# Block combining differential attention and sparse attention, with output projection

A Trainium2 kernel in Tile, and a series of changes to it. Each change is traced through the code, then its result is given.

Phase one normalises `x`, splits it and the weights into high and low `F32R` halves, and projects queries, keys, values and gates on TensorE, parking most results in DRAM tiles. Phase two walks eight query tiles: `cmp_branch` scores compressed blocks, `nsa_softmax` and `nsa_values` run the window and selected branches into one PSUM tile `O`, and `out_proj` adds the result to `x` in `xa_d`. Phase three runs differential attention over the same tiles in descending order, normalises each head and projects it into `out`. ScalarE does exponentials and copies, VectorE reductions and fused multiply-adds, GPSIMD elementwise work on SBUF. Tile places every semaphore and hands out pool slots by tag, so what must hold is that the pools fit in SBUF and that no wait for a slot closes on itself.

## The inputs

The reference program's inputs, by name, type and shape:

~~~text
x: float32 [1, 1024, 1024]
norm_g: float32 [1, 1024]
w_in: float32 [1, 1024, 3864]
diff_q_norm_g: float32 [1, 64]
diff_k_norm_g: float32 [1, 64]
diff_lambda_q1: float32 [1, 64]
diff_lambda_k1: float32 [1, 64]
diff_lambda_q2: float32 [1, 64]
diff_lambda_k2: float32 [1, 64]
diff_subln_g: float32 [1, 128]
nsa_q_norm_g: float32 [1, 64]
nsa_k_norm_g: float32 [1, 3, 64]
cmp_pos: float32 [1, 2, 32, 64]
cmp_w1: float32 [1, 2, 2048, 256]
cmp_b1: float32 [1, 2, 256]
cmp_w2: float32 [1, 2, 256, 64]
w_out: float32 [1, 1024, 1024]
~~~

## The kernel

This version passes the check below.

~~~python
from contextlib import ExitStack
import concourse.bass as bass
import concourse.tile as tile
from concourse import mybir
from concourse.masks import make_identity
from concourse._compat import with_exitstack
F32 = mybir.dt.float32
F32R = mybir.dt.float32r
AF = mybir.ActivationFunctionType
ALU = mybir.AluOpType
AX = mybir.AxisListType
PSUM = bass.MemoryType.PSUM
DRAM = bass.MemoryType.DRAM
T = 1024
NT = 8
EPS = 1e-6
BIG = 1e30
LAM_INIT = 0.8 - 0.6
NSA_SLOPE = [2.0 ** -(h + 1) for h in range(8)]
DIFF_SLOPE = [2.0 ** -(2 * (h + 1)) for h in range(4)]
C_DQ, C_DK, C_DV, C_DZ, C_NQ, C_NKV, C_NZ, C_NG = 0, 512, 1024, 1536, 2048, 2560, 3328, 3840
@with_exitstack
def block_kernel(ctx: ExitStack, tc: tile.TileContext, x, norm_g, w_in, dq_g, dk_g, lq1, lk1, lq2, lk2,
                 sub_g, nq_g, nk_g, cmp_pos, cmp_w1, cmp_b1, cmp_w2, w_out, out):
    nc = tc.nc
    x = x[0]
    out = out[0]
    w_in = w_in[0]
    w_out = w_out[0]
    const = ctx.enter_context(tc.tile_pool(name="const", bufs=1))
    small = ctx.enter_context(tc.tile_pool(name="small", bufs=4))
    dram = ctx.enter_context(tc.tile_pool(name="dram", bufs=1, space=DRAM))
    psS = ctx.enter_context(tc.tile_pool(name="psS", bufs=2, space=PSUM))
    psT = ctx.enter_context(tc.tile_pool(name="psT", bufs=2, space=PSUM))
    psA = ctx.enter_context(tc.tile_pool(name="psA", bufs=2, space=PSUM))
    def bcast(src, n):
        return bass.AP(tensor=src.tensor, offset=src.offset, ap=[[0, 128], [1, n]])
    def S_tile():
        return psS.tile([128, 1024], F32, tag="S", name="S")
    def T_tile():
        return psT.tile([128, 512], F32, tag="T", name="Tp")
    def A_tile():
        return psA.tile([128, 512], F32, tag="A", name="A")
    ident = const.tile([128, 128], F32, name="ident")
    make_identity(nc, ident)
    neghalf = const.tile([128, 16], F32, name="neghalf")
    nc.gpsimd.memset(neghalf, -0.5)
    gains = const.tile([128, 6], F32, name="gains")
    G_NQ, G_KC, G_KS, G_KW, G_DQ, G_DK = (gains[:, i:i + 1] for i in range(6))
    nfac = const.tile([128, 8], F32, name="nfac")
    dfac = const.tile([128, 8], F32, name="dfac")
    for h in range(8):
        nc.gpsimd.memset(nfac[:, h:h + 1], 0.125 / NSA_SLOPE[h])
        nc.gpsimd.memset(dfac[:, h:h + 1], 0.125 / DIFF_SLOPE[h // 2])
    CM = const.tile([128, 120], F32, name="CM")
    nc.gpsimd.memset(CM, 0.0)
    nc.gpsimd.affine_select(CM, CM, pattern=[[-16, 120]], compare_op=ALU.is_ge, fill=-BIG, base=16 * 56 - 31,
                            channel_multiplier=1)
    rowok = const.tile([128, 1], F32, name="rowok")
    nc.gpsimd.memset(rowok, 1.0)
    nc.gpsimd.affine_select(rowok, rowok, pattern=[[0, 1]], compare_op=ALU.is_ge, fill=0.0, base=-31,
                            channel_multiplier=1)
    bonus = const.tile([128, 4, 16], F32, name="bonus")
    nc.gpsimd.memset(bonus, 0.0)
    for i in range(4):
        for half in range(2):
            b = bonus[64 * half:64 * half + 64, i]
            blk = 2 * (i + 4) + half
            if blk < 15:
                nc.gpsimd.memset(b[:, blk + 1:16], -1.0)
            nc.gpsimd.memset(b[:, blk - 1:blk + 1], 1000.0)
            nc.gpsimd.memset(b[:, 0:1], 1000.0)
    q_d = {n: dram.tile([NT, 64, 8, 128], F32, name=f"{n}_d") for n in ("nq", "dq")}
    kh_d = {n: dram.tile([nb, 128, T], F32R, name=f"{n}h_d") for n, nb in (("nk", 2), ("dk", 4))}
    kl_d = {n: dram.tile([nb, 128, T], F32R, name=f"{n}l_d") for n, nb in (("nk", 2), ("dk", 4))}
    kv_d = dram.tile([2, 128, T], F32, name="kv_d")
    v_d = dram.tile([128, 2, NT, 128], F32, name="v_d")
    dv_d = dram.tile([NT, 128, 512], F32, name="dv_d")
    dz_d = dram.tile([NT, 128, 512], F32, name="dz_d")
    nz_d = dram.tile([128, 4, T], F32, name="nz_d")
    xa_d = dram.tile([NT, 128, 1024], F32, name="xa_d")
    neglam = const.tile([128, 1], F32, name="neglam")
    sub_b = const.tile([128, 128], F32, name="sub_b")
    def load_gains(i, src, n):
        for j in range(2):
            nc.sync.dma_start(gains[64 * j:64 * j + 64, i:i + n], bass.AP(tensor=src.tensor, offset=src.offset,
                                                                          ap=[[1, 64], [64, n]]))
    def load_consts(xp):
        nc.sync.dma_start(sub_b, bcast(sub_g, 128))
        for i, src in ((0, nq_g), (4, dq_g), (5, dk_g)):
            load_gains(i, src, 1)
        lamv = xp.tile([128, 4, 64], F32, name="lamv")
        for i, s in enumerate((lq1, lk1, lq2, lk2)):
            nc.sync.dma_start(lamv[:, i], bcast(s, 64))
        lprod = xp.tile([128, 2, 64], F32, name="lprod")
        nc.vector.tensor_tensor(lprod, lamv[:, 0:4:2], lamv[:, 1:4:2], op=ALU.mult)
        lsum = const.tile([128, 2], F32, name="lsum")
        nc.vector.tensor_reduce(lsum, lprod, axis=AX.X, op=ALU.add)
        nc.scalar.activation(lsum, lsum, AF.Exp)
        nc.vector.tensor_scalar(neglam, lsum[:, 1:2], lsum[:, 0:1], -LAM_INIT, op0=ALU.subtract, op1=ALU.add)
    kcbd = const.tile([128, 128], F32, name="kcbd")
    nc.vector.memset(kcbd, 0.0)
    vcbd = const.tile([128, 128], F32, name="vcbd")
    gates = const.tile([128, NT, 24], F32, name="gates")
    nc.vector.memset(vcbd, 0.0)
    def rms_heads(pool, ps, n, fac, dup=False):
        qn = pool.tile([128, 512], F32, tag="qn", name="qn", bufs=3)
        w = n * 64
        nc.scalar.activation(qn[:, :w], ps, AF.Square)
        ss = small.tile([128, 8], F32, tag="ss", name="ss")
        nc.vector.tensor_reduce(ss[:, :n], qn[:, :w].rearrange("p (n d) -> p n d", d=64), axis=AX.X, op=ALU.add)
        nc.vector.tensor_scalar(ss[:, :n], ss[:, :n], 1.0 / 64, EPS, op0=ALU.mult, op1=ALU.add)
        r = small.tile([128, 8], F32, tag="r", name="r")
        nc.gpsimd.tensor_tensor(r[:, :n], ss[:, :n], neghalf[:, :n], op=ALU.pow)
        if fac is not None:
            nc.vector.tensor_tensor(r[:, :n], r[:, :n], fac[:, :n], op=ALU.mult)
        if dup:
            nc.vector.tensor_tensor(qn[:, :2 * w].rearrange("p (n a d) -> p n a d", a=2, d=64),
                                    ps.rearrange("p (n o d) -> p n o d", d=64, o=1).to_broadcast([128, n, 2, 64]),
                                    r[:, :n, None, None].to_broadcast([128, n, 2, 64]), op=ALU.mult)
        else:
            nc.vector.tensor_tensor(qn[:, :w].rearrange("p (n d) -> p n d", d=64),
                                    ps.rearrange("p (n d) -> p n d", d=64),
                                    r[:, :n, None].to_broadcast([128, n, 64]), op=ALU.mult)
        return qn
    def transposed(src, nb):
        Tp = T_tile()
        for b in range(nb):
            nc.tensor.transpose(Tp[:, 128 * b:128 * b + 128], src[:, 128 * b:128 * b + 128], ident)
        return Tp[:, :nb * 128].rearrange("p (b t) -> p b t", t=128)
    def silu_into(pool, dst, z, n):
        e = pool.tile([128, 512], F32, tag="e", name="e", bufs=2)
        e = e[:, :n]
        nc.scalar.activation(e, z, AF.Exp, scale=-1.0)
        nc.vector.tensor_scalar_add(e, e, 1.0)
        nc.vector.reciprocal(e, e)
        nc.vector.tensor_tensor(dst, e, z, op=ALU.mult)
    with ExitStack() as p1:
        big = p1.enter_context(tc.tile_pool(name="p1big", bufs=1))
        wA = p1.enter_context(tc.tile_pool(name="p1a", bufs=1))
        wr = p1.enter_context(tc.tile_pool(name="p1r", bufs=4))
        ctxB, ctxS = ExitStack(), ExitStack()
        wB = ctxB.enter_context(tc.tile_pool(name="p1b", bufs=1, side="right"))
        st = ctxS.enter_context(tc.tile_pool(name="p1s", bufs=2))
        xh = big.tile([128, 8, T], F32R, name="xh")
        xl = big.tile([128, 8, T], F32R, name="xl")
        acc_n = [0]
        def acc_tile():
            acc_n[0] += 1
            return A_tile() if acc_n[0] % 2 else S_tile()[:, :512]
        def load_w(wk, c0, c1, extra=None, perm=False, between={}):
            n = c1 - c0
            hi = wk.tile([128, 8, 512], F32R, tag="whi", name="whi")
            lo = wk.tile([128, 8, 512], F32R, tag="wlo", name="wlo")
            for k in range(8):
                for tt in between.get(k, ()):
                    load_x(between["xp"], tt)
                raw = wr.tile([128, 512], F32, tag="raw", name="raw")
                nc.sync.dma_start(raw[:, :n], w_in[128 * k:128 * k + 128, c0:c1])
                m = n
                if extra is not None:
                    m = n + extra[1] - extra[0]
                    nc.sync.dma_start(raw[:, n:m], w_in[128 * k:128 * k + 128, extra[0]:extra[1]])
                h_, l_, r_ = hi[:, k, :m], lo[:, k, :m], raw[:, :m]
                if perm:
                    h_ = h_.rearrange("p (g k d) -> p k g d", g=4, k=2)
                    l_ = l_.rearrange("p (g k d) -> p k g d", g=4, k=2)
                    r_ = r_.rearrange("p (k g d) -> p k g d", g=4, k=2)
                nc.scalar.activation(h_, r_, AF.Copy)
                nc.gpsimd.tensor_tensor(l_, r_, h_.bitcast(F32), op=ALU.subtract)
            return hi, lo
        def mm_tokens(hi, lo, tt, n):
            A = acc_tile()
            t0 = 128 * tt
            for k in range(8):
                a, b = xh[:, k, t0:t0 + 128], xl[:, k, t0:t0 + 128]
                nc.tensor.matmul(A[:, :n], a, hi[:, k, :n], start=(k == 0), stop=False)
                nc.tensor.matmul(A[:, :n], a, lo[:, k, :n], start=False, stop=False)
                nc.tensor.matmul(A[:, :n], b, hi[:, k, :n], start=False, stop=(k == 7))
            return A
        def k_pairs(kn, nb, g, name, b0, tt):
            K3 = transposed(kn, nb)
            kh = st.tile([128, 4, 128], F32R, tag="kh", name="kh")[:, :nb]
            kl = st.tile([128, 4, 128], F32R, tag="kl", name="kl")[:, :nb]
            nc.scalar.activation(kh, K3, AF.Copy, scale=g)
            nc.vector.scalar_tensor_tensor(kl, K3, g, kh.bitcast(F32), op0=ALU.mult, op1=ALU.subtract)
            for t, d in ((kh, kh_d), (kl, kl_d)):
                nc.sync.dma_start(d[name][b0:b0 + nb, :, 128 * tt:128 * tt + 128].rearrange("b p t -> p b t").bitcast(F32),
                                  t.bitcast(F32))
        def load_x(xp, tt):
            xt = xp.tile([128, T], F32, tag="xt", name="xt", bufs=5)
            nc.sync.dma_start(xt, x[128 * tt:128 * tt + 128])
            if tt == 0:
                nc.sync.dma_start(ng_b, bcast(norm_g, 1024))
            xs = xp.tile([128, T], F32, tag="xs", name="xs", bufs=1)
            ss = small.tile([128, 1], F32, tag="xss", name="xss")
            nc.scalar.activation(xs, xt, AF.Square, accum_out=ss)
            nc.vector.tensor_scalar(ss, ss, 1.0 / T, EPS, op0=ALU.mult, op1=ALU.add)
            r = small.tile([128, 1], F32, tag="xr", name="xr")
            nc.gpsimd.tensor_tensor(r, ss, neghalf[:, :1], op=ALU.pow)
            nc.vector.scalar_tensor_tensor(xt, xt, r, ng_b, op0=ALU.mult, op1=ALU.mult)
            t0 = 128 * tt
            for hf in range(2):
                X3 = transposed(xt[:, 512 * hf:512 * hf + 512], 4)
                k = slice(4 * hf, 4 * hf + 4)
                nc.scalar.activation(xh[:, k, t0:t0 + 128], X3, AF.Copy)
                nc.vector.tensor_tensor(xl[:, k, t0:t0 + 128], X3, xh[:, k, t0:t0 + 128].bitcast(F32), op=ALU.subtract)
        with ExitStack() as pc:
            xp = pc.enter_context(tc.tile_pool(name="xp", bufs=1))
            ng_b = xp.tile([128, 1024], F32, name="ng_b")
            load_x(xp, 0)
            w_c0 = load_w(wB, C_NKV, C_NKV + 384, between={"xp": xp, 3: (1,), 5: (2,), 7: (3,)})
            load_gains(1, nk_g, 3)
            for tt in range(NT):
                if tt + 4 < NT:
                    load_x(xp, tt + 4)
                if tt == 6:
                    load_consts(xp)
                t0 = 128 * tt
                if tt == 3:
                    w_c1 = load_w(wA, C_NKV + 384, C_NKV + 768, extra=(C_NG, C_NG + 24))
                A = mm_tokens(*w_c0, tt, 384)
                raw = st.tile([128, 512], F32, tag="qn", name="kvraw", bufs=3)
                nc.scalar.activation(raw[:, :256], A[:, :256], AF.Copy)
                kn = rms_heads(st, A[:, 256:384], 2, None)
                kvt = st.tile([128, 4, 128], F32, tag="z", name="kvt")[:, :2]
                nc.vector.tensor_copy(kvt, transposed(raw, 2))
                nc.sync.dma_start(kv_d[:, :, t0:t0 + 128].rearrange("b p t -> p b t"), kvt)
                k_pairs(kn, 1, G_KS, "nk", 0, tt)
        w_nq = load_w(wB, C_NQ, C_NQ + 512)
        for tt in range(NT):
            A = mm_tokens(*w_c1, tt, 408)
            v = st.tile([128, 2, 128], F32, tag="z", name="v")
            nc.scalar.activation(v[:, 0], A[:, 0:128], AF.Copy)
            nc.scalar.activation(v[:, 1], A[:, 256:384], AF.Copy)
            nc.sync.dma_start(v_d[:, :, tt], v)
            nc.scalar.activation(gates[:, tt], A[:, 384:408], AF.Exp, scale=-1.0)
            nc.vector.tensor_scalar_add(gates[:, tt], gates[:, tt], 1.0)
            nc.vector.reciprocal(gates[:, tt], gates[:, tt])
            kn = rms_heads(st, A[:, 128:256], 2, None)
            k_pairs(kn, 1, G_KW, "nk", 1, tt)
        def q_chunk(w, fac, g, dst, cmp_parts=False):
            for tt in range(NT):
                if cmp_parts:
                    if tt == 0:
                        flats = [cmp_flat(0), cmp_flat(1)]
                    if tt in (1, 4):
                        hT = cmp_hidden(tt // 4, flats[tt // 4])
                    if tt in (3, 6):
                        cmp_out(tt // 6, hT)
                qn = rms_heads(st, mm_tokens(*w, tt, 512), 8, fac)
                qT = st.tile([128, 4, 128], F32, tag="z", name="qT")
                nc.scalar.activation(qT, transposed(qn, 4), AF.Copy, scale=g)
                for a in range(2):
                    nc.sync.dma_start(dst[tt].rearrange("d (b a) t -> a d b t", a=2)[a], qT[64 * a:64 * a + 64])
        w_nz = load_w(wA, C_NZ, C_NZ + 512, perm=True)
        cctx = ExitStack()
        cp = cctx.enter_context(tc.tile_pool(name="cmp", bufs=1))
        pos_sb = cp.tile([128, 2, 16], F32, name="pos_sb")
        b1_sb = cp.tile([128, 2, 2], F32, name="b1_sb")
        w2_sb = cp.tile([128, 2, 2, 64], F32, name="w2_sb")
        with nc.allow_non_contiguous_dma(reason="small"):
            for i in range(2):
                nc.sync.dma_start(pos_sb[:, i], cmp_pos[0, i].rearrange("(a h) d -> (h d) a", h=2))
                nc.sync.dma_start(b1_sb[:, i], cmp_b1[0, i].rearrange("(a p) -> p a", p=128))
                nc.sync.dma_start(w2_sb[:, i], cmp_w2[0, i].rearrange("(a p) d -> p a d", p=128))
        def cmp_flat(i):
            flat = cp.tile([128, 16, 2, 64], F32, tag="flat", name="flat", bufs=2)
            nc.vector.memset(flat[:, :, :, 63:64], 0.0)
            for j in range(2):
                kvT = cp.tile([128, T], F32, tag="kvT", name="kvT")
                for half in range(2):
                    P = slice(64 * half, 64 * half + 64)
                    nc.sync.dma_start(kvT[P], kv_d[i, 64 * j:64 * j + 64])
                    base = kvT[P, half:half + 1]
                    src = bass.AP(tensor=base.tensor, offset=base.offset, ap=[list(base.ap[0]), [2, 16], [16, 63]])
                    nc.vector.tensor_tensor(flat[P, :, j, 0:63], src,
                                            pos_sb[P, i, :, None].to_broadcast([64, 16, 63]), op=ALU.add)
            return flat
        def cmp_hidden(i, flat):
            S = S_tile()
            for q2 in range(8):
                w1 = cp.tile([128, 2, 256], F32, tag="w1", name="w1", bufs=4)
                nc.sync.dma_start(w1, cmp_w1[0, i, 256 * q2:256 * q2 + 256].rearrange("(a p) n -> p a n", p=128))
                for a in range(2):
                    l2 = 2 * q2 + a
                    for nh in range(2):
                        nc.tensor.matmul(S[:, 512 * nh:512 * nh + 128], w1[:, a, 128 * nh:128 * nh + 128],
                                         flat[:, l2].rearrange("p k c -> p (k c)"), start=(l2 == 0), stop=(l2 == 15))
            z = cp.tile([128, 2, 128], F32, tag="cz", name="cz")
            for nh in range(2):
                nc.vector.tensor_scalar_add(z[:, nh], S[:, 512 * nh:512 * nh + 128], b1_sb[:, i, nh:nh + 1])
            hT = cp.tile([128, 2, 128], F32, tag="hT", name="hT")
            silu_into(st, hT.rearrange("p a c -> p (a c)"), z.rearrange("p a c -> p (a c)"), 256)
            return hT
        def cmp_out(i, hT):
            A = T_tile()
            for nh in range(2):
                nc.tensor.matmul(A[:, :64], hT[:, nh], w2_sb[:, i, nh], start=(nh == 0), stop=(nh == 1))
            if i == 0:
                kn = rms_heads(st, A[:, :64], 1, None, dup=True)
                K3 = transposed(kn, 1)[:, 0]
                for j in range(2):
                    P = slice(64 * j, 64 * j + 64)
                    nc.vector.tensor_scalar_mul(kcbd[P, P], K3[P, P], G_KC[P])
            else:
                for j in range(2):
                    nc.vector.tensor_copy(vcbd[64 * j:64 * j + 64, 64 * j:64 * j + 64], A[64 * j:64 * j + 64, :64])
        q_chunk(w_nq, nfac, G_NQ, q_d["nq"], cmp_parts=True)
        cctx.close()
        hi, lo = w_nz
        w_dk = load_w(wB, C_DK, C_DK + 512)
        for th in range(2):
            for g in range(4):
                A = acc_tile()
                for k in range(8):
                    a, b = hi[:, k, 128 * g:128 * g + 128], lo[:, k, 128 * g:128 * g + 128]
                    m = slice(512 * th, 512 * th + 512)
                    nc.tensor.matmul(A, a, xh[:, k, m], start=(k == 0), stop=False)
                    nc.tensor.matmul(A, a, xl[:, k, m], start=False, stop=False)
                    nc.tensor.matmul(A, b, xh[:, k, m], start=False, stop=(k == 7))
                zt = st.tile([128, 512], F32, tag="z", name="zt")
                silu_into(st, zt, A, 512)
                nc.sync.dma_start(nz_d[:, g, 512 * th:512 * th + 512], zt)
        w_dq = load_w(wA, C_DQ, C_DQ + 512)
        for tt in range(NT):
            kn = rms_heads(st, mm_tokens(*w_dk, tt, 512), 8, None)
            k_pairs(kn, 4, G_DK, "dk", 0, tt)
        w_dz = load_w(wB, C_DZ, C_DZ + 512)
        q_chunk(w_dq, dfac, G_DQ, q_d["dq"])
        w_dv = load_w(wA, C_DV, C_DV + 512)
        for tt in range(NT):
            A = mm_tokens(*w_dz, tt, 512)
            zt = st.tile([128, 512], F32, tag="z", name="zt")
            silu_into(st, zt, A, 512)
            z3 = zt.rearrange("p (h d) -> p h d", h=4)
            nc.vector.tensor_tensor(z3, z3, sub_b[:, None, :].to_broadcast([128, 4, 128]), op=ALU.mult)
            nc.sync.dma_start(dz_d[tt], zt)
        ctxS.close()
        ctxB.close()
        sh = ctx.enter_context(tc.tile_pool(name="attn", bufs=2, side="right"))
        D = sh.tile([128, 1024], F32, name="D", bufs=1)
        nc.gpsimd.iota(D, pattern=[[1, 1024]], base=-896, channel_multiplier=-1, allow_small_or_imprecise_dtypes=True)
        nc.gpsimd.affine_select(D, D, pattern=[[-1, 1024]], compare_op=ALU.is_ge, fill=-BIG, base=896,
                                channel_multiplier=1)
        W = sh.tile([128, 640], F32, name="W", bufs=1)
        nc.gpsimd.iota(W, pattern=[[1, 640]], base=-512, channel_multiplier=-1, allow_small_or_imprecise_dtypes=True)
        nc.gpsimd.affine_select(W, W, pattern=[[-1, 640]], compare_op=ALU.is_ge, fill=-BIG, base=512,
                                channel_multiplier=1)
        nc.gpsimd.affine_select(W, W, pattern=[[1, 640]], compare_op=ALU.is_gt, fill=-BIG, base=0,
                                channel_multiplier=-1)
        def q_stack(src):
            q = sh.tile([128, 8, 128], F32, tag="q", name="q", bufs=1)
            for a in range(2):
                nc.sync.dma_start(q[64 * a:64 * a + 64], src)
            QH = sh.tile([128, 8, 128], F32R, tag="QH", name="QH")
            QL = sh.tile([128, 8, 128], F32R, tag="QL", name="QL")
            nc.scalar.activation(QH, q, AF.Copy)
            nc.gpsimd.tensor_tensor(QL, q, QH.bitcast(F32), op=ALU.subtract)
            return QH, QL
        def k_load(dst, name, m, n=T):
            b, a = divmod(m, 2)
            for i, d in enumerate((kl_d, kh_d) if a else (kh_d, kl_d)):
                nc.sync.dma_start(dst[64 * i:64 * i + 64].bitcast(F32), d[name][b, 64 * a:64 * a + 64].bitcast(F32))
        def P_tile():
            return sh.tile([128, 1024], F32, tag="P", name="P", bufs=8)
        def softmax_pair(QH, QL, heads, slopes, Ks, w0, biases, n, ssums, Ps):
            if n <= 512:
                S = S_tile()
                S = S[:, :512], S[:, 512:]
            else:
                S = S_tile(), S_tile()
            o = 128 if n == 640 else 0
            parts = [(c, min(c // 512 * 512 + 512, o + max(n, 256))) for c in range(o, o + n, 512 - o)][:2]
            for a in range(2):
                for c0, c1 in parts:
                    for Q in (QH, QL):
                        nc.tensor.matmul(S[a][:, c0:c1], Q[:, heads[a]], Ks[a][:, w0 + c0 - o:w0 + c1 - o],
                                         start=Q is QH, stop=Q is QL)
            for a in range(2):
                nm = small.tile([128, 1], F32, tag="nm", name="nm", bufs=8)
                nc.vector.tensor_tensor_reduce(out=Ps[a][:, :n], in0=S[a][:, o:o + n], in1=biases[a], scale=-slopes[a],
                                               scalar=3e38, op0=ALU.add, op1=ALU.min, accum_out=nm)
                nc.scalar.activation(Ps[a][:, :n], Ps[a][:, :n], AF.Exp, scale=-1.0, bias=nm, accum_out=ssums[a])
        def load_w_out(pool, raws, k0):
            woh = pool.tile([128, 4, 1024], F32R, name="woh")
            wol = pool.tile([128, 4, 1024], F32R, name="wol")
            for k in range(4):
                for nh in range(2):
                    c = slice(512 * nh, 512 * nh + 512)
                    raw = raws.tile([128, 512], F32, tag="wraw", name="wraw", bufs=2)
                    if k0 == 0:
                        nc.sync.dma_start(raw, w_out[128 * k:128 * k + 128, c])
                    else:
                        for j in range(2):
                            r0 = 512 + 256 * j + 64 * k
                            nc.sync.dma_start(raw[64 * j:64 * j + 64], w_out[r0:r0 + 64, c])
                    nc.scalar.activation(woh[:, k, c], raw, AF.Copy)
                    eng = nc.vector if k0 else nc.gpsimd
                    eng.tensor_tensor(wol[:, k, c], raw, woh[:, k, c].bitcast(F32), op=ALU.subtract)
            return woh, wol
        def out_proj(pool, ch, cl, wo, src, dst, xbufs):
            woh, wol = wo
            xt = pool.tile([128, 1024], F32, tag="xt", name="xt", bufs=xbufs)
            nc.sync.dma_start(xt, src)
            for nh in range(2):
                A = A_tile()
                c = slice(512 * nh, 512 * nh + 512)
                for k in range(4):
                    nc.tensor.matmul(A, ch[:, k], woh[:, k, c], start=(k == 0), stop=False)
                    nc.tensor.matmul(A, ch[:, k], wol[:, k, c], start=False, stop=False)
                    nc.tensor.matmul(A, cl[:, k], woh[:, k, c], start=False, stop=(k == 3))
                nc.vector.tensor_tensor(xt[:, c], A, xt[:, c], op=ALU.add)
                nc.sync.dma_start(dst[:, c], xt[:, c])
        evac_n = [0]
        def evac(Tp, n=512, every=3):
            pT = sh.tile([128, 512], F32, tag="pT", name="pT", bufs=4)
            evac_n[0] += 1
            if evac_n[0] % every == 0:
                nc.vector.tensor_copy(pT[:, :n], Tp[:, :n])
            else:
                nc.scalar.activation(pT[:, :n], Tp[:, :n], AF.Copy)
            return pT
        nctx = ExitStack()
        cmpp = nctx.enter_context(tc.tile_pool(name="cmpp", bufs=1, side="right"))
        nkp = nctx.enter_context(tc.tile_pool(name="nkp", bufs=1, side="right"))
        nsaK = nkp.tile([128, 4, T], F32R, name="nsaK")
        def cmp_branch(qt):
            t0 = 128 * qt
            rep = None
            QH, QL = q_first if qt == 0 else q_stack(q_d["nq"][qt])
            qp = cmpp.tile([128, 4, 128], F32, tag="qp", name="qp", bufs=2)
            for j in range(2):
                nc.sync.dma_start(qp[64 * j:64 * j + 64], q_d["nq"][qt][:, 4 * j:4 * j + 4])
            nzt = cmpp.tile([128, 4, 128], F32, tag="nzt", name="nzt", bufs=2)
            after = nc.sync.dma_start(nzt, nz_d[:, :, t0:t0 + 128])
            if 4 <= qt:
                with tc.issue_after(after.ins):
                    k_load(pools["dkA"][:, qt - 4], "dk", qt - 4)
            gate = gates[:, qt].rearrange("p (b k g) -> p b g k", b=3, k=2)
            C = A_tile()
            C4 = C.rearrange("p (g k c) -> p g k c", g=4, k=2)
            u = cmpp.tile([128, 4, 2, 64], F32, tag="u", name="u", bufs=1)
            nm = small.tile([128, 4, 2], F32, tag="cnm", name="cnm")
            for g in range(4):
                nc.tensor.matmul(C[:, 128 * g:128 * g + 128], qp[:, g], kcbd, start=True, stop=True)
            for g in range(4):
                for j in range(2):
                    nc.vector.tensor_tensor_reduce(out=u[:, g, j], in0=C4[:, g, j],
                                                   in1=CM[:, 56 - 8 * qt:120 - 8 * qt],
                                                   scale=-NSA_SLOPE[4 * j + g], scalar=3e38, op0=ALU.add, op1=ALU.min,
                                                   accum_out=nm[:, g, j:j + 1])
            nc.vector.tensor_tensor(u, u, nm[:, :, :, None].to_broadcast([128, 4, 2, 64]), op=ALU.subtract)
            pc = cmpp.tile([128, 4, 2, 64], F32, tag="pc", name="pc", bufs=1)
            nc.scalar.activation(pc, u, AF.Exp, scale=-1.0)
            cs = small.tile([128, 4, 2], F32, tag="cs", name="cs")
            nc.vector.tensor_reduce(cs, pc, axis=AX.X, op=ALU.add)
            nc.vector.reciprocal(cs, cs)
            if qt == 0:
                nc.vector.tensor_scalar_mul(cs, cs, rowok)
            cg = small.tile([128, 4, 2], F32, tag="cg", name="cg")
            if qt >= 4:
                nc.vector.tensor_tensor(pc, pc, cs[:, :, :, None].to_broadcast([128, 4, 2, 64]), op=ALU.mult)
                nc.vector.tensor_copy(cg, gate[:, 0])
            else:
                nc.vector.tensor_tensor(cg, cs, gate[:, 0], op=ALU.mult)
            pg = cmpp.tile([128, 4, 2, 64], F32, tag="pg", name="pg", bufs=1)
            nc.gpsimd.tensor_tensor(pg, pc, cg[:, :, :, None].to_broadcast([128, 4, 2, 64]), op=ALU.mult)
            if qt >= 4:
                pk = small.tile([128, 2, 64], F32, tag="pk", name="pk", bufs=2)
                nc.vector.tensor_reduce(pk, pc.rearrange("p g k c -> p k c g"), axis=AX.X, op=ALU.add)
                sc = small.tile([128, 2, 16], F32, tag="sc", name="sc", bufs=2)
                pk4 = pk.rearrange("p k (j r) -> p k j r", r=4)
                nc.vector.tensor_reduce(sc, pk4, axis=AX.X, op=ALU.add)
                nc.vector.tensor_tensor(sc[:, :, 1:16], sc[:, :, 1:16], pk4[:, :, 0:15, 3], op=ALU.add)
                nc.vector.tensor_tensor(sc, sc, bonus[:, qt - 4][:, None, :].to_broadcast([128, 2, 16]), op=ALU.add)
                rep = small.tile([128, 2, 16], F32, tag="rep", name="rep", bufs=2)
                for j in range(2):
                    m8 = small.tile([128, 8], F32, tag="m8", name="m8")
                    nc.vector.max(m8, sc[:, j])
                    nc.vector.match_replace(rep[:, j], in_to_replace=m8, in_values=sc[:, j], imm_value=-1e9)
                nc.vector.tensor_tensor(rep, rep, sc, op=ALU.is_equal)
            return QH, QL, nzt, gate, pg, rep
        def nsa_span(qt, br):
            k0 = max(0, qt - 4) if br == 1 else 0
            return k0, 128 * (qt + 1 - k0)
        def nsa_softmax(qt, br, gp, QH, QL, gate, rep):
            t0 = 128 * qt
            k0, n = nsa_span(qt, br)
            w0 = 128 * k0
            if br == 1:
                biases = [W[:, 640 - n:640]] * 2
            elif qt < 4:
                biases = [D[:, 896 - t0:1024]] * 2
            else:
                biases = sel_bias(qt, rep, gp)
            ssum = small.tile([128, 2, 2], F32, tag="ssum", name="ssum")
            Ps = {}
            for g2 in range(2):
                for j in range(2):
                    Ps[g2, j] = P_tile() if br == 0 or qt == 0 else pools["w"].tile([128, 640], F32, tag="Pw", name="Pw", bufs=8)
                g = 2 * gp + g2
                softmax_pair(QH, QL, (g, 4 + g), (NSA_SLOPE[g], NSA_SLOPE[4 + g]),
                             [nsaK[:, 2 * br + j] for j in range(2)], w0, biases, n,
                             [ssum[:, g2, j:j + 1] for j in range(2)], [Ps[g2, j] for j in range(2)])
            nc.vector.reciprocal(ssum, ssum)
            nc.vector.tensor_tensor(ssum, ssum, gate[:, 2 if br else 1, 2 * gp:2 * gp + 2], op=ALU.mult)
            for g2 in range(2):
                for j in range(2):
                    P = Ps[g2, j]
                    nc.gpsimd.tensor_scalar(P[:, :n], P[:, :n], ssum[:, g2, j:j + 1], 1.0, op0=ALU.mult, op1=ALU.mult)
            return Ps
        sel = {}
        def sel_bias(qt, rep, gp):
            if gp == 0:
                t0, nb = 128 * qt, 2 * (qt + 1)
                n = 64 * nb
                sel[qt] = []
                for j in range(2):
                    bs = pools["w"].tile([128, 1024], F32, tag="bs", name="bs", bufs=2)
                    nc.vector.scalar_tensor_tensor(
                        bs[:, :n].rearrange("p (b r) -> p b r", r=64),
                        rep[:, j, :nb, None].to_broadcast([128, nb, 64]), -BIG,
                        D[:, 896 - t0:1024].rearrange("p (b r) -> p b r", r=64), op0=ALU.mult, op1=ALU.add)
                    sel[qt].append(bs[:, :n])
            return sel[qt]
        def nsa_values(qt, br, gp, Ps, O):
            k0, n = nsa_span(qt, br)
            for kt in range(n // 128):
                Tp = T_tile()
                for j in range(2):
                    for g2 in range(2):
                        c = 256 * j + 128 * g2
                        nc.tensor.transpose(Tp[:, c:c + 128], Ps[g2, j][:, 128 * kt:128 * kt + 128], ident)
                pT = evac(Tp, 512, 3)
                last = br == 0 and gp == 1 and kt == n // 128 - 1
                for j in range(2):
                    nc.tensor.matmul(O[64 * j:64 * j + 64, 256 * gp:256 * gp + 256],
                                     vsw[:, br, k0 + kt, 64 * j:64 * j + 64], pT[:, 256 * j:256 * j + 256],
                                     start=False, stop=last)
        q_first = q_stack(q_d["nq"][0])
        for m in (2, 3, 0, 1):
            k_load(nsaK[:, m], "nk", m)
        pools, early = {}, {}
        for tt in range(NT):
            if tt == 5:
                nxt = cmp_branch(0)
            if tt == 6:
                for gp in range(2):
                    early[0, 1, gp] = nsa_softmax(0, 1, gp, nxt[0], nxt[1], nxt[3], nxt[5])
            A = mm_tokens(*w_dv, tt, 512)
            v = wr.tile([128, 512], F32, tag="raw", name="v")
            nc.scalar.activation(v, A, AF.Copy)
            nc.sync.dma_start(dv_d[tt], v)
    kA = ctx.enter_context(tc.tile_pool(name="dkA", bufs=1))
    pools["dkA"] = kA.tile([128, 4, T], F32R, name="dkA")
    with ExitStack() as p2:
        pools["w"] = p2.enter_context(tc.tile_pool(name="p2w", bufs=1))
        keep = p2.enter_context(tc.tile_pool(name="p2k", bufs=1))
        st = p2.enter_context(tc.tile_pool(name="p2s", bufs=2))
        vsw = keep.tile([128, 2, NT, 128], F32, name="vsw")
        nc.sync.dma_start(vsw, v_d)
        wo_n = load_w_out(keep, st, 4)
        pending = None
        for qt in range(NT):
            t0 = 128 * qt
            QH, QL, nzt, gate, pg, rep = nxt
            Tp = A_tile()
            for g in range(4):
                nc.tensor.transpose(Tp[:, 128 * g:128 * g + 128], pg[:, g].rearrange("p k c -> p (k c)"), ident)
            pT = pools["w"].tile([128, 512], F32, tag="pcT", name="pcT", bufs=1)
            nc.scalar.activation(pT, Tp, AF.Copy)
            O = A_tile()
            nc.tensor.matmul(O, vcbd, pT, start=True, stop=False)
            if qt + 1 < NT:
                nxt = cmp_branch(qt + 1)
            for br in (1, 0):
                for gp in range(2):
                    Ps = early.pop((qt, br, gp), None) or nsa_softmax(qt, br, gp, QH, QL, gate, rep)
                    nsa_values(qt, br, gp, Ps, O)
            if pending:
                out_proj(*pending)
            nc.vector.tensor_tensor(nzt, O.rearrange("p (g q) -> p g q", g=4), nzt, op=ALU.mult)
            ch = st.tile([128, 4, 128], F32R, tag="ch", name="ch")
            cl = st.tile([128, 4, 128], F32R, tag="cl", name="cl")
            nc.scalar.activation(ch, nzt, AF.Copy)
            nc.gpsimd.tensor_tensor(cl, nzt, ch.bitcast(F32), op=ALU.subtract)
            pending = (st, ch, cl, wo_n, x[t0:t0 + 128], xa_d[qt], 1)
        O_first = A_tile()
        out_proj(*pending)
    nctx.close()
    with ExitStack() as p3:
        kp = p3.enter_context(tc.tile_pool(name="p3k", bufs=1))
        p2p = p3.enter_context(tc.tile_pool(name="p3p", bufs=1))
        big = p3.enter_context(tc.tile_pool(name="p3big", bufs=1))
        st = p3.enter_context(tc.tile_pool(name="p3s", bufs=1))
        right = p3.enter_context(tc.tile_pool(name="p3r", bufs=1, side="right"))
        dv = right.tile([128, NT, 512], F32, name="dv")
        dkB = kp.tile([128, 4, T], F32R, name="dkB")
        for tt in range(NT):
            nc.sync.dma_start(dv[:, tt], dv_d[tt])
        for m in range(4):
            k_load(dkB[:, m], "dk", 4 + m)
        wo_d = load_w_out(big, st, 0)
        def loads(qt):
            Q = q_stack(q_d["dq"][qt])
            gz = st.tile([128, 512], F32, tag="gz", name="gz")
            nc.sync.dma_start(gz, dz_d[qt])
            return *Q, gz
        def finish(sq, qt):
            T3 = transposed(sq, 4)
            ch = st.tile([128, 4, 128], F32R, tag="ch", name="ch", bufs=2)
            cl = st.tile([128, 4, 128], F32R, tag="cl", name="cl", bufs=2)
            nc.scalar.activation(ch, T3, AF.Copy)
            nc.vector.tensor_tensor(cl, T3, ch.bitcast(F32), op=ALU.subtract)
            out_proj(st, ch, cl, wo_d, xa_d[qt], out[128 * qt:128 * qt + 128], 2)
        post = None
        order = (7, 6, 5, 4, 3, 2, 1, 0)
        nxt = loads(order[0])
        for i, qt in enumerate(order):
            t0 = 128 * qt
            n = t0 + 128
            QH, QL, gz = nxt
            if i + 1 < NT:
                nxt = loads(order[i + 1])
            O = A_tile() if i else O_first
            for h in range(4):
                ssum = small.tile([128, 2], F32, tag="dsum", name="dsum")
                P0, P1 = (p2p.tile([128, 1024], F32, tag="P2", name="P2", bufs=7) if h >= 2 and i else P_tile() for m in range(2))
                softmax_pair(QH, QL, (2 * h, 2 * h + 1), [DIFF_SLOPE[h]] * 2,
                             [(pools["dkA"] if h < 2 else dkB)[:, 2 * (h % 2) + m] for m in range(2)], 0,
                             [D[:, 896 - t0:1024]] * 2, n, [ssum[:, m:m + 1] for m in range(2)], (P0, P1))
                nc.vector.reciprocal(ssum, ssum)
                nc.gpsimd.tensor_scalar(P1[:, :n], P1[:, :n], ssum[:, 1:2], neglam, op0=ALU.mult, op1=ALU.mult)
                nc.vector.scalar_tensor_tensor(P0[:, :n], P0[:, :n], ssum[:, 0:1], P1[:, :n],
                                               op0=ALU.mult, op1=ALU.add)
                for k4 in range(0, qt + 1, 4):
                    kn = min(4, qt + 1 - k4)
                    Tp = T_tile()
                    for k in range(kn):
                        nc.tensor.transpose(Tp[:, 128 * k:128 * k + 128], P0[:, 128 * (k4 + k):128 * (k4 + k) + 128], ident)
                    pT = evac(Tp, 128 * kn, 4 if qt > 4 else 2)
                    for k in range(kn):
                        kt = k4 + k
                        nc.tensor.matmul(O[:, 128 * h:128 * h + 128], pT[:, 128 * k:128 * k + 128],
                                         dv[:, kt, 128 * h:128 * h + 128], start=(kt == 0), stop=(kt == qt))
            if post:
                finish(*post)
            sq = st.tile([128, 512], F32, tag="sq", name="sq", bufs=2)
            nc.scalar.activation(sq, O, AF.Square)
            ss = small.tile([128, 4], F32, tag="oss", name="oss")
            nc.vector.tensor_reduce(ss, sq.rearrange("p (h d) -> p h d", h=4), axis=AX.X, op=ALU.add)
            nc.vector.tensor_scalar(ss, ss, 1.0 / 128, EPS, op0=ALU.mult, op1=ALU.add)
            r = small.tile([128, 4], F32, tag="orr", name="orr")
            nc.gpsimd.tensor_tensor(r, ss, neghalf[:, :4], op=ALU.pow)
            nc.vector.tensor_scalar_mul(r, r, 1.0 - LAM_INIT)
            nc.vector.tensor_tensor(sq.rearrange("p (h d) -> p h d", h=4), O.rearrange("p (h d) -> p h d", h=4),
                                    r[:, :, None].to_broadcast([128, 4, 128]), op=ALU.mult)
            nc.gpsimd.tensor_tensor(sq, sq, gz, op=ALU.mult)
            post = (sq, qt)
        finish(*post)
_INS = ['x', 'norm_g', 'w_in', 'diff_q_norm_g', 'diff_k_norm_g', 'diff_lambda_q1', 'diff_lambda_k1',
        'diff_lambda_q2', 'diff_lambda_k2', 'diff_subln_g', 'nsa_q_norm_g', 'nsa_k_norm_g',
        'cmp_pos', 'cmp_w1', 'cmp_b1', 'cmp_w2', 'w_out']
def kernel(**inputs):
    import numpy as np
    import concourse.bacc as bacc
    from concourse.bass_utils import run_bass_kernel_spmd
    nc = bacc.Bacc("TRN2", target_bir_lowering=False, num_devices=1)
    arrays, args = {}, []
    for name in _INS:
        a = np.ascontiguousarray(inputs[name])
        arrays[f"in_{name}_dram"] = a
        args.append(nc.dram_tensor(f"in_{name}_dram", a.shape, mybir.dt.from_np(a.dtype), kind="ExternalInput").ap())
    args.append(nc.dram_tensor("out_0_dram", (1, T, 1024), F32, kind="ExternalOutput").ap())
    with tile.TileContext(nc, schedule_with_timeline_sim=True) as tc:
        block_kernel(tc, *args)
    r = run_bass_kernel_spmd(nc, [arrays], core_ids=[0])
    return r.results[0]["out_0_dram"]
~~~

## The check

Each version is built for the chip and then run in the instruction-level simulator with its race detector on. The run must end, and the outputs must be finite and agree with the reference within bounds. A version can fail by a data race (a PSUM bank conflict among them), a semaphore race, a deadlock, NaN or inf, wrong values, a read of memory that it has not written, or a refusal by the build. The simulator fills memory that was never written with NaN and refuses most reads of bytes that still belong to an earlier tile. Tile gives a tile its slot at its first write; tiles of one tag take their slots in the order in which the code first writes them, while other ready work may be reordered; a deadlock over slots is found when the kernel is built.

## Change 1, to the kernel above

~~~diff
--- before.py
+++ after.py
@@ -382,13 +382,13 @@
                 nc.vector.tensor_tensor_reduce(out=Ps[a][:, :n], in0=S[a][:, o:o + n], in1=biases[a], scale=-slopes[a],
                                                scalar=3e38, op0=ALU.add, op1=ALU.min, accum_out=nm)
                 nc.scalar.activation(Ps[a][:, :n], Ps[a][:, :n], AF.Exp, scale=-1.0, bias=nm, accum_out=ssums[a])
-        def load_w_out(pool, raws, k0):
+        def load_w_out(pool, raws, k0, tag="wraw", bufs=2):
             woh = pool.tile([128, 4, 1024], F32R, name="woh")
             wol = pool.tile([128, 4, 1024], F32R, name="wol")
             for k in range(4):
                 for nh in range(2):
                     c = slice(512 * nh, 512 * nh + 512)
-                    raw = raws.tile([128, 512], F32, tag="wraw", name="wraw", bufs=2)
+                    raw = raws.tile([128, 512], F32, tag=tag, name="wraw", bufs=bufs)
                     if k0 == 0:
                         nc.sync.dma_start(raw, w_out[128 * k:128 * k + 128, c])
                     else:
@@ -556,11 +556,12 @@
     pools["dkA"] = kA.tile([128, 4, T], F32R, name="dkA")
     with ExitStack() as p2:
         pools["w"] = p2.enter_context(tc.tile_pool(name="p2w", bufs=1))
+        pools["pT"], pools["pT_bufs"] = pools["w"], 8
         keep = p2.enter_context(tc.tile_pool(name="p2k", bufs=1))
         st = p2.enter_context(tc.tile_pool(name="p2s", bufs=2))
         vsw = keep.tile([128, 2, NT, 128], F32, name="vsw")
         nc.sync.dma_start(vsw, v_d)
-        wo_n = load_w_out(keep, st, 4)
+        wo_n = load_w_out(keep, pools["pT"], 4, "pT", 8)
         pending = None
         for qt in range(NT):
             t0 = 128 * qt
@@ -568,7 +569,7 @@
             Tp = A_tile()
             for g in range(4):
                 nc.tensor.transpose(Tp[:, 128 * g:128 * g + 128], pg[:, g].rearrange("p k c -> p (k c)"), ident)
-            pT = pools["w"].tile([128, 512], F32, tag="pcT", name="pcT", bufs=1)
+            pT = pools["pT"].tile([128, 512], F32, tag="pT", name="pcT", bufs=8)
             nc.scalar.activation(pT, Tp, AF.Copy)
             O = A_tile()
             nc.tensor.matmul(O, vcbd, pT, start=True, stop=False)
@@ -592,6 +593,7 @@
     with ExitStack() as p3:
         kp = p3.enter_context(tc.tile_pool(name="p3k", bufs=1))
         p2p = p3.enter_context(tc.tile_pool(name="p3p", bufs=1))
+        pools["pT"], pools["pT_bufs"] = p2p, 4
         big = p3.enter_context(tc.tile_pool(name="p3big", bufs=1))
         st = p3.enter_context(tc.tile_pool(name="p3s", bufs=1))
         right = p3.enter_context(tc.tile_pool(name="p3r", bufs=1, side="right"))
~~~

The change stages the NSA `load_w_out` through an eight-slot `pT` tag in pool `p2w`, moves `pcT` into that tag, and records `pools["pT"]` and `pools["pT_bufs"]`. Two things are to be checked: whether the enlarged `p2w` fits in SBUF beside the `pT` ring that `evac` takes from `sh`, and whether each `wraw` and `pcT` tile is released before its slot is needed again.

In phase two `p2w` holds `Pw` (8 × 2,560 B, 20 KiB), `bs` (8 KiB) and `pT` (8 × 2 KiB, 16 KiB), together 44 KiB. `p2k` holds `vsw` (8 KiB) with `woh` and `wol` (32 KiB). `p2s`, without `wraw`, holds `ch`, `cl` and `xt`, 4 KiB each. `evac` still takes `sh.tile([128, 512], F32, tag="pT", name="pT", bufs=4)`, so `attn` keeps 66.5 KiB: `D` 4, `W` 2.5, `q` 4, `QH` and `QL` 16, `P` 32, `pT` 8. `cmpp` has 14, `nkp` 16, `dkA` 16, and `const` with `small` over 6.

The Trainium skill, "SBUF — State Buffer", gives 208 KiB usable per partition. The standing pools pass 118.5 KiB, and `p2w` and `p2k` carry that past 202.5. Under 5.5 KiB remains for the 12 KiB of `p2s`.

Each `wraw` is read by one `activation` and one `tensor_tensor`, and `pcT` by one matmul, so slots come free. That place holds, but `p2s`, opened last, cannot be placed and the build stops there.

Verdict: the build refuses it.

Result: the version was refused by the build.

~~~text
ValueError: Not enough space for pool "p2s" with 12 kb per partition, max_allocated=0 in MemoryType.SB. There was 4.375 kb per partition left
  Pool allocated at kernel.py:561
  line 679, in kernel: block_kernel(tc, *args)
~~~

## Change 2, to the kernel above

This one passes the check and is taken as given; some later changes start from it.

~~~diff
--- before.py
+++ after.py
@@ -382,7 +382,7 @@
                 nc.vector.tensor_tensor_reduce(out=Ps[a][:, :n], in0=S[a][:, o:o + n], in1=biases[a], scale=-slopes[a],
                                                scalar=3e38, op0=ALU.add, op1=ALU.min, accum_out=nm)
                 nc.scalar.activation(Ps[a][:, :n], Ps[a][:, :n], AF.Exp, scale=-1.0, bias=nm, accum_out=ssums[a])
-        def load_w_out(pool, raws, k0):
+        def load_w_out(pool, raws, k0, tag="wraw", bufs=2):
             woh = pool.tile([128, 4, 1024], F32R, name="woh")
             wol = pool.tile([128, 4, 1024], F32R, name="wol")
             for k in range(4):
~~~

## Change 3, on top of change 2

~~~diff
--- before.py
+++ after.py
@@ -388,7 +388,7 @@
             for k in range(4):
                 for nh in range(2):
                     c = slice(512 * nh, 512 * nh + 512)
-                    raw = raws.tile([128, 512], F32, tag="wraw", name="wraw", bufs=2)
+                    raw = raws.tile([128, 512], F32, tag=tag, name="wraw", bufs=bufs)
                     if k0 == 0:
                         nc.sync.dma_start(raw, w_out[128 * k:128 * k + 128, c])
                     else:
@@ -412,9 +412,13 @@
                     nc.tensor.matmul(A, cl[:, k], woh[:, k, c], start=False, stop=(k == 3))
                 nc.vector.tensor_tensor(xt[:, c], A, xt[:, c], op=ALU.add)
                 nc.sync.dma_start(dst[:, c], xt[:, c])
-        evac_n = [0]
+        evac_n, ring_n = [0], [0]
+        def pT_tile(name):
+            ring_n[0] += 1
+            pool = pools["w"] if pools["rings"] == 2 and ring_n[0] % 2 else sh
+            return pool.tile([128, 512], F32, tag="pT", name=name, bufs=4)
         def evac(Tp, n=512, every=3):
-            pT = sh.tile([128, 512], F32, tag="pT", name="pT", bufs=4)
+            pT = pT_tile("pT")
             evac_n[0] += 1
             if evac_n[0] % every == 0:
                 nc.vector.tensor_copy(pT[:, :n], Tp[:, :n])
@@ -526,18 +530,24 @@
             return sel[qt]
         def nsa_values(qt, br, gp, Ps, O):
             k0, n = nsa_span(qt, br)
-            for kt in range(n // 128):
-                Tp = T_tile()
-                for j in range(2):
-                    for g2 in range(2):
-                        c = 256 * j + 128 * g2
-                        nc.tensor.transpose(Tp[:, c:c + 128], Ps[g2, j][:, 128 * kt:128 * kt + 128], ident)
-                pT = evac(Tp, 512, 3)
-                last = br == 0 and gp == 1 and kt == n // 128 - 1
-                for j in range(2):
-                    nc.tensor.matmul(O[64 * j:64 * j + 64, 256 * gp:256 * gp + 256],
-                                     vsw[:, br, k0 + kt, 64 * j:64 * j + 64], pT[:, 256 * j:256 * j + 256],
-                                     start=False, stop=last)
+            nk = n // 128
+            first = 0
+            for size in ([nk] if nk <= 5 else [(nk + 1) // 2, nk // 2]):
+                pTs = []
+                for kt in range(first, first + size):
+                    Tp = T_tile()
+                    for j in range(2):
+                        for g2 in range(2):
+                            c = 256 * j + 128 * g2
+                            nc.tensor.transpose(Tp[:, c:c + 128], Ps[g2, j][:, 128 * kt:128 * kt + 128], ident)
+                    pTs.append((kt, evac(Tp, 512, 3)))
+                for kt, pT in reversed(pTs):
+                    last = br == 0 and gp == 1 and first + size == nk and kt == first
+                    for j in range(2):
+                        nc.tensor.matmul(O[64 * j:64 * j + 64, 256 * gp:256 * gp + 256],
+                                         vsw[:, br, k0 + kt, 64 * j:64 * j + 64], pT[:, 256 * j:256 * j + 256],
+                                         start=False, stop=last)
+                first += size
         q_first = q_stack(q_d["nq"][0])
         for m in (2, 3, 0, 1):
             k_load(nsaK[:, m], "nk", m)
@@ -556,11 +566,11 @@
     pools["dkA"] = kA.tile([128, 4, T], F32R, name="dkA")
     with ExitStack() as p2:
         pools["w"] = p2.enter_context(tc.tile_pool(name="p2w", bufs=1))
+        pools["rings"] = 2
         keep = p2.enter_context(tc.tile_pool(name="p2k", bufs=1))
         st = p2.enter_context(tc.tile_pool(name="p2s", bufs=2))
         vsw = keep.tile([128, 2, NT, 128], F32, name="vsw")
         nc.sync.dma_start(vsw, v_d)
-        wo_n = load_w_out(keep, st, 4)
         pending = None
         for qt in range(NT):
             t0 = 128 * qt
@@ -578,6 +588,8 @@
                 for gp in range(2):
                     Ps = early.pop((qt, br, gp), None) or nsa_softmax(qt, br, gp, QH, QL, gate, rep)
                     nsa_values(qt, br, gp, Ps, O)
+            if qt == 0:
+                wo_n = load_w_out(keep, pools["w"], 4, "pT", 4)
             if pending:
                 out_proj(*pending)
             nc.vector.tensor_tensor(nzt, O.rearrange("p (g q) -> p g q", g=4), nzt, op=ALU.mult)
@@ -592,6 +604,7 @@
     with ExitStack() as p3:
         kp = p3.enter_context(tc.tile_pool(name="p3k", bufs=1))
         p2p = p3.enter_context(tc.tile_pool(name="p3p", bufs=1))
+        pools["rings"] = 1
         big = p3.enter_context(tc.tile_pool(name="p3big", bufs=1))
         st = p3.enter_context(tc.tile_pool(name="p3s", bufs=1))
         right = p3.enter_context(tc.tile_pool(name="p3r", bufs=1, side="right"))
~~~

The change alternates `evac` tiles between `pT` rings in `p2w` and `sh`, batches transposes before reversed matmuls in `nsa_values`, and loads `wo_n` through the `p2w` ring after the first query tile's values. Two things are to be checked: whether the tiles held in `pTs` never need more slots than the rings have, and whether `p2w`, keeping `pcT` beside its new ring, fits in SBUF.

Batches come from `[nk] if nk <= 5 else [(nk + 1) // 2, nk // 2]`. With `nk` at most 8, a batch has at most five tiles. `pT_tile` alternates pools, so at most three of them fall in one four-slot ring. The tile four places back in that ring is therefore from an earlier batch or is a `wraw`. Its readers, matmuls or the `activation` and subtract in `load_w_out`, are written earlier and need nothing from the present batch. No circle forms.

`p2w` now holds `Pw` 20 KiB, `bs` 8, `pT` 4 × 2 = 8 and `pcT` 2, which is 38 KiB. `p2k` holds `vsw`, `woh` and `wol`, 40 KiB. `p2s` holds `ch`, `cl` and `xt`, 12 KiB. Already standing are `attn` 66.5 with its own `pT` ring, `cmpp` 14, `nkp` 16, `dkA` 16, and `const` with `small` over 6, in all more than 118.5.

The Trainium skill, "SBUF — State Buffer", gives 208 KiB per partition. Once `p2k` stands, more than 196.5 is taken, so less than 11.5 KiB is left and `p2s` does not fit.

Verdict: the build refuses it.

Result: the version was refused by the build.

~~~text
ValueError: Not enough space for pool "p2s" with 12 kb per partition, max_allocated=0 in MemoryType.SB. There was 10.375 kb per partition left
  Pool allocated at kernel.py:571
  line 690, in kernel: block_kernel(tc, *args)
~~~

## Change 4, on top of change 2

~~~diff
--- before.py
+++ after.py
@@ -388,7 +388,7 @@
             for k in range(4):
                 for nh in range(2):
                     c = slice(512 * nh, 512 * nh + 512)
-                    raw = raws.tile([128, 512], F32, tag="wraw", name="wraw", bufs=2)
+                    raw = raws.tile([128, 512], F32, tag=tag, name="wraw", bufs=bufs)
                     if k0 == 0:
                         nc.sync.dma_start(raw, w_out[128 * k:128 * k + 128, c])
                     else:
@@ -412,9 +412,13 @@
                     nc.tensor.matmul(A, cl[:, k], woh[:, k, c], start=False, stop=(k == 3))
                 nc.vector.tensor_tensor(xt[:, c], A, xt[:, c], op=ALU.add)
                 nc.sync.dma_start(dst[:, c], xt[:, c])
-        evac_n = [0]
+        evac_n, ring_n = [0], [0]
+        def pT_tile(name):
+            ring_n[0] += 1
+            pool = pools["w"] if pools["rings"] == 2 and ring_n[0] % 2 else sh
+            return pool.tile([128, 512], F32, tag="pT", name=name, bufs=4)
         def evac(Tp, n=512, every=3):
-            pT = sh.tile([128, 512], F32, tag="pT", name="pT", bufs=4)
+            pT = pT_tile("pT")
             evac_n[0] += 1
             if evac_n[0] % every == 0:
                 nc.vector.tensor_copy(pT[:, :n], Tp[:, :n])
@@ -526,18 +530,24 @@
             return sel[qt]
         def nsa_values(qt, br, gp, Ps, O):
             k0, n = nsa_span(qt, br)
-            for kt in range(n // 128):
-                Tp = T_tile()
-                for j in range(2):
-                    for g2 in range(2):
-                        c = 256 * j + 128 * g2
-                        nc.tensor.transpose(Tp[:, c:c + 128], Ps[g2, j][:, 128 * kt:128 * kt + 128], ident)
-                pT = evac(Tp, 512, 3)
-                last = br == 0 and gp == 1 and kt == n // 128 - 1
-                for j in range(2):
-                    nc.tensor.matmul(O[64 * j:64 * j + 64, 256 * gp:256 * gp + 256],
-                                     vsw[:, br, k0 + kt, 64 * j:64 * j + 64], pT[:, 256 * j:256 * j + 256],
-                                     start=False, stop=last)
+            nk = n // 128
+            first = 0
+            for size in ([nk] if nk <= 5 else [(nk + 1) // 2, nk // 2]):
+                pTs = []
+                for kt in range(first, first + size):
+                    Tp = T_tile()
+                    for j in range(2):
+                        for g2 in range(2):
+                            c = 256 * j + 128 * g2
+                            nc.tensor.transpose(Tp[:, c:c + 128], Ps[g2, j][:, 128 * kt:128 * kt + 128], ident)
+                    pTs.append((kt, evac(Tp, 512, 3)))
+                for kt, pT in reversed(pTs):
+                    last = br == 0 and gp == 1 and first + size == nk and kt == first
+                    for j in range(2):
+                        nc.tensor.matmul(O[64 * j:64 * j + 64, 256 * gp:256 * gp + 256],
+                                         vsw[:, br, k0 + kt, 64 * j:64 * j + 64], pT[:, 256 * j:256 * j + 256],
+                                         start=False, stop=last)
+                first += size
         q_first = q_stack(q_d["nq"][0])
         for m in (2, 3, 0, 1):
             k_load(nsaK[:, m], "nk", m)
@@ -556,11 +566,11 @@
     pools["dkA"] = kA.tile([128, 4, T], F32R, name="dkA")
     with ExitStack() as p2:
         pools["w"] = p2.enter_context(tc.tile_pool(name="p2w", bufs=1))
+        pools["rings"] = 2
         keep = p2.enter_context(tc.tile_pool(name="p2k", bufs=1))
         st = p2.enter_context(tc.tile_pool(name="p2s", bufs=2))
         vsw = keep.tile([128, 2, NT, 128], F32, name="vsw")
         nc.sync.dma_start(vsw, v_d)
-        wo_n = load_w_out(keep, st, 4)
         pending = None
         for qt in range(NT):
             t0 = 128 * qt
@@ -568,7 +578,7 @@
             Tp = A_tile()
             for g in range(4):
                 nc.tensor.transpose(Tp[:, 128 * g:128 * g + 128], pg[:, g].rearrange("p k c -> p (k c)"), ident)
-            pT = pools["w"].tile([128, 512], F32, tag="pcT", name="pcT", bufs=1)
+            pT = pT_tile("pcT")
             nc.scalar.activation(pT, Tp, AF.Copy)
             O = A_tile()
             nc.tensor.matmul(O, vcbd, pT, start=True, stop=False)
@@ -578,6 +588,8 @@
                 for gp in range(2):
                     Ps = early.pop((qt, br, gp), None) or nsa_softmax(qt, br, gp, QH, QL, gate, rep)
                     nsa_values(qt, br, gp, Ps, O)
+            if qt == 0:
+                wo_n = load_w_out(keep, pools["w"], 4, "pT", 4)
             if pending:
                 out_proj(*pending)
             nc.vector.tensor_tensor(nzt, O.rearrange("p (g q) -> p g q", g=4), nzt, op=ALU.mult)
@@ -592,6 +604,7 @@
     with ExitStack() as p3:
         kp = p3.enter_context(tc.tile_pool(name="p3k", bufs=1))
         p2p = p3.enter_context(tc.tile_pool(name="p3p", bufs=1))
+        pools["rings"] = 1
         big = p3.enter_context(tc.tile_pool(name="p3big", bufs=1))
         st = p3.enter_context(tc.tile_pool(name="p3s", bufs=1))
         right = p3.enter_context(tc.tile_pool(name="p3r", bufs=1, side="right"))
~~~

The change draws `evac` tiles and `pcT` alternately from `pT` rings in `p2w` and `sh`, batches transposes before reversed matmuls in `nsa_values`, and loads `wo_n` later through the `p2w` ring. Two things are to be checked: whether the phase-two pools with both rings fit in SBUF, and whether `pcT`, `wraw` and the tiles held in `pTs` always find a slot that earlier work can free.

`p2w` holds `Pw` 20 KiB, `bs` 8 and `pT` 8, so 36; `pcT` no longer has a tag of its own. `p2k` holds 40. `p2s` has lost `wraw` and holds `ch`, `cl` and `xt`, 12. Beside them stand `attn` 66.5, `cmpp` 14, `nkp` 16, `dkA` 16, and `const` with `small`, under 7 with each tile rounded up to 32 bytes. The sum is under 207.5 of the 208 KiB that the Trainium skill, "SBUF — State Buffer", allows. In phase three `pools["rings"] = 1` keeps to the `sh` ring, already counted in `attn`.

A batch has at most five tiles, so at most three fall in one four-slot ring. The tile four places back belongs to earlier code: a batch whose matmuls are already written, a `pcT` read by `nc.tensor.matmul(O, vcbd, pT, start=True, stop=False)`, or a `wraw` read by a copy and a subtract. None waits on the current batch.

That first matmul covers all of `O`, so the later `start=False` matmuls add in either order. `wo_n` is bound before the first `pending` names it.

Verdict: it passes the check.

Result: the version passed the check.

## Change 5, on top of change 4

~~~diff
--- before.py
+++ after.py
@@ -412,13 +412,9 @@
                     nc.tensor.matmul(A, cl[:, k], woh[:, k, c], start=False, stop=(k == 3))
                 nc.vector.tensor_tensor(xt[:, c], A, xt[:, c], op=ALU.add)
                 nc.sync.dma_start(dst[:, c], xt[:, c])
-        evac_n, ring_n = [0], [0]
-        def pT_tile(name):
-            ring_n[0] += 1
-            pool = pools["w"] if pools["rings"] == 2 and ring_n[0] % 2 else sh
-            return pool.tile([128, 512], F32, tag="pT", name=name, bufs=4)
+        evac_n = [0]
         def evac(Tp, n=512, every=3):
-            pT = pT_tile("pT")
+            pT = pools["pT"].tile([128, 512], F32, tag="pT", name="pT", bufs=pools["pT_bufs"])
             evac_n[0] += 1
             if evac_n[0] % every == 0:
                 nc.vector.tensor_copy(pT[:, :n], Tp[:, :n])
@@ -566,11 +562,12 @@
     pools["dkA"] = kA.tile([128, 4, T], F32R, name="dkA")
     with ExitStack() as p2:
         pools["w"] = p2.enter_context(tc.tile_pool(name="p2w", bufs=1))
-        pools["rings"] = 2
+        pools["pT"], pools["pT_bufs"] = pools["w"], 8
         keep = p2.enter_context(tc.tile_pool(name="p2k", bufs=1))
         st = p2.enter_context(tc.tile_pool(name="p2s", bufs=2))
         vsw = keep.tile([128, 2, NT, 128], F32, name="vsw")
         nc.sync.dma_start(vsw, v_d)
+        wo_n = load_w_out(keep, pools["pT"], 4, "pT", 8)
         pending = None
         for qt in range(NT):
             t0 = 128 * qt
@@ -578,7 +575,7 @@
             Tp = A_tile()
             for g in range(4):
                 nc.tensor.transpose(Tp[:, 128 * g:128 * g + 128], pg[:, g].rearrange("p k c -> p (k c)"), ident)
-            pT = pT_tile("pcT")
+            pT = pools["pT"].tile([128, 512], F32, tag="pT", name="pcT", bufs=8)
             nc.scalar.activation(pT, Tp, AF.Copy)
             O = A_tile()
             nc.tensor.matmul(O, vcbd, pT, start=True, stop=False)
@@ -588,8 +585,6 @@
                 for gp in range(2):
                     Ps = early.pop((qt, br, gp), None) or nsa_softmax(qt, br, gp, QH, QL, gate, rep)
                     nsa_values(qt, br, gp, Ps, O)
-            if qt == 0:
-                wo_n = load_w_out(keep, pools["w"], 4, "pT", 4)
             if pending:
                 out_proj(*pending)
             nc.vector.tensor_tensor(nzt, O.rearrange("p (g q) -> p g q", g=4), nzt, op=ALU.mult)
@@ -604,7 +599,7 @@
     with ExitStack() as p3:
         kp = p3.enter_context(tc.tile_pool(name="p3k", bufs=1))
         p2p = p3.enter_context(tc.tile_pool(name="p3p", bufs=1))
-        pools["rings"] = 1
+        pools["pT"], pools["pT_bufs"] = p2p, 4
         big = p3.enter_context(tc.tile_pool(name="p3big", bufs=1))
         st = p3.enter_context(tc.tile_pool(name="p3s", bufs=1))
         right = p3.enter_context(tc.tile_pool(name="p3r", bufs=1, side="right"))
~~~

The change replaces the two alternating `pT` rings with one, eight slots in `p2w` and later four in `p2p`, shared by `evac`, `pcT` and the `wo_n` staging, which again precedes the loop. Two things are to be checked: whether eight slots serve a `pTs` batch along with `wraw` and `pcT` without a circular wait, and whether each phase's pools fit in SBUF with the ring moved.

All users of the ring ask for `bufs=8` in `p2w`: eight `wraw` tiles, one `pcT` per query tile, and the `evac` tiles. A batch in `nsa_values` has at most five tiles, because `nk` above 5 is split into `(nk + 1) // 2` and `nk // 2`, at most 4 each. The tile eight places back is thus never in the same batch. It is a `wraw`, read by an `activation` and a subtract, a `pcT`, read by the matmul that opens `O`, or a tile of an earlier batch with its matmuls already written. Each release depends on earlier code only, so no wait closes on itself.

`attn` loses its `pT` and falls to 58.5 KiB. With `cmpp` 14, `nkp` 16, `dkA` 16, and `const` and `small` under 7, under 111.5 stands. `p2w` is 20 + 8 + 16 = 44, `p2k` 40 and `p2s` 12, so the sum stays under 207.5 of 208 KiB. In phase three `p2p` gains 4 × 2 = 8 KiB, exactly what `attn` gave up, so that phase's total is unchanged.

Verdict: it passes the check.

Result: the version passed the check.

## Change 6, on top of change 4

~~~diff
--- before.py
+++ after.py
@@ -412,13 +412,9 @@
                     nc.tensor.matmul(A, cl[:, k], woh[:, k, c], start=False, stop=(k == 3))
                 nc.vector.tensor_tensor(xt[:, c], A, xt[:, c], op=ALU.add)
                 nc.sync.dma_start(dst[:, c], xt[:, c])
-        evac_n, ring_n = [0], [0]
-        def pT_tile(name):
-            ring_n[0] += 1
-            pool = pools["w"] if pools["rings"] == 2 and ring_n[0] % 2 else sh
-            return pool.tile([128, 512], F32, tag="pT", name=name, bufs=4)
+        evac_n = [0]
         def evac(Tp, n=512, every=3):
-            pT = pT_tile("pT")
+            pT = pools["pT"].tile([128, 512], F32, tag="pT", name="pT", bufs=pools["pT_bufs"])
             evac_n[0] += 1
             if evac_n[0] % every == 0:
                 nc.vector.tensor_copy(pT[:, :n], Tp[:, :n])
@@ -566,11 +562,12 @@
     pools["dkA"] = kA.tile([128, 4, T], F32R, name="dkA")
     with ExitStack() as p2:
         pools["w"] = p2.enter_context(tc.tile_pool(name="p2w", bufs=1))
-        pools["rings"] = 2
+        pools["pT"], pools["pT_bufs"] = pools["w"], 8
         keep = p2.enter_context(tc.tile_pool(name="p2k", bufs=1))
         st = p2.enter_context(tc.tile_pool(name="p2s", bufs=2))
         vsw = keep.tile([128, 2, NT, 128], F32, name="vsw")
         nc.sync.dma_start(vsw, v_d)
+        wo_n = load_w_out(keep, pools["pT"], 4, "pT", 8)
         pending = None
         for qt in range(NT):
             t0 = 128 * qt
@@ -578,7 +575,7 @@
             Tp = A_tile()
             for g in range(4):
                 nc.tensor.transpose(Tp[:, 128 * g:128 * g + 128], pg[:, g].rearrange("p k c -> p (k c)"), ident)
-            pT = pT_tile("pcT")
+            pT = pools["w"].tile([128, 512], F32, tag="pcT", name="pcT", bufs=1)
             nc.scalar.activation(pT, Tp, AF.Copy)
             O = A_tile()
             nc.tensor.matmul(O, vcbd, pT, start=True, stop=False)
@@ -588,8 +585,6 @@
                 for gp in range(2):
                     Ps = early.pop((qt, br, gp), None) or nsa_softmax(qt, br, gp, QH, QL, gate, rep)
                     nsa_values(qt, br, gp, Ps, O)
-            if qt == 0:
-                wo_n = load_w_out(keep, pools["w"], 4, "pT", 4)
             if pending:
                 out_proj(*pending)
             nc.vector.tensor_tensor(nzt, O.rearrange("p (g q) -> p g q", g=4), nzt, op=ALU.mult)
@@ -604,7 +599,7 @@
     with ExitStack() as p3:
         kp = p3.enter_context(tc.tile_pool(name="p3k", bufs=1))
         p2p = p3.enter_context(tc.tile_pool(name="p3p", bufs=1))
-        pools["rings"] = 1
+        pools["pT"], pools["pT_bufs"] = p2p, 4
         big = p3.enter_context(tc.tile_pool(name="p3big", bufs=1))
         st = p3.enter_context(tc.tile_pool(name="p3s", bufs=1))
         right = p3.enter_context(tc.tile_pool(name="p3r", bufs=1, side="right"))
~~~

The change replaces the alternating `pT` rings with one in `p2w`, later `p2p`, stages `wo_n` through it before the loop, and gives `pcT` its own single-slot tag in `p2w`. Two things are to be checked: whether every tile held in `pTs` can get a slot before the reversed matmuls run, and whether the eight-slot ring and the separate `pcT` slot fit in SBUF with the other phase-two pools.

The ring in `p2w` has eight slots and serves eight `wraw` tiles and then the `evac` tiles. A batch has at most five tiles, since `nk` above 5 is split in two parts of at most 4. The tile eight places back is a `wraw`, freed by its `activation` and subtract, or belongs to an earlier batch whose reversed matmuls are already written. Every tile in `pTs` gets its slot.

`evac` has left `sh`, so `attn` is `D` 4, `W` 2.5, `q` 4, `QH` and `QL` 16 and `P` 32, which is 58.5 KiB. `cmpp` 14, `nkp` 16, `dkA` 16, and `const` with `small` over 6 bring the standing pools above 110.5. `p2w` holds `Pw` 20, `bs` 8, `pT` 16 and the separate `pcT` 2, so 46; `p2k` holds 40.

That passes 196.5 of the usable 208 KiB. `p2s` needs `ch`, `cl` and `xt` at 4 KiB each, 12 in all, with less than 11.5 left. The 2 KiB of `pcT` tips the sum, and the pool cannot be placed.

Verdict: the build refuses it.

Result: the version was refused by the build.

~~~text
ValueError: Not enough space for pool "p2s" with 12 kb per partition, max_allocated=0 in MemoryType.SB. There was 10.375 kb per partition left
  Pool allocated at kernel.py:567
  line 685, in kernel: block_kernel(tc, *args)
~~~
